# A change to a kernel

A Trainium2 kernel in raw Bass for eight cores. Each change is traced through the code before it is run; then its result is given, and at the end why.

## The inputs

From the reference program:

~~~python
D_MODEL = 1024
BATCH = 8
SEQ = 8192
DEPTH = 1
DEC_BATCH = 16
DEC_SEQ = 32
PAST_LEN = 2048
CHUNK = 64
SGU_CHUNK = 128
N_SGU_HEADS = 4
SGU_WIDTH = D_MODEL // 2
SGU_HEAD_DIM = SGU_WIDTH // N_SGU_HEADS
N_CONV_GROUPS = 4
CONV_WIDTH = D_MODEL // 2
CONV_K = 3
MIX_WIDTH = SGU_WIDTH + CONV_WIDTH
IN_PROJ = 2 * SGU_WIDTH + 3 * CONV_WIDTH
N_MEM = 256
N_MEM_HEADS = 4
MEM_HEAD_DIM = D_MODEL // N_MEM_HEADS
D_FF = -(-8 * D_MODEL // (3 * 256)) * 256
ALPHA = (2.0 * DEPTH) ** 0.25
BETA = (8.0 * DEPTH) ** -0.25
LN_EPS = 1e-5
kernel_name = 'hybrid_sgu_shortconv_memxattn_step'
def setup_inputs(seed: int = 0) -> dict:
    key = jax.random.key(seed)
    ks = iter(jax.random.split(key, 40))
    nrm = lambda shape, scale: jax.random.normal(next(ks), shape, jnp.float32) * scale
    gain = lambda shape: 1.0 + nrm(shape, 0.01)
    L = DEPTH
    return {
        'x_prompt': nrm((BATCH, SEQ, D_MODEL), 1.0),
        'x_sample': nrm((DEC_BATCH, DEC_SEQ, D_MODEL), 1.0),
        'cache_mem_k': nrm((L, DEC_BATCH, N_MEM, N_MEM_HEADS, MEM_HEAD_DIM), 1.0),
        'cache_mem_v': nrm((L, DEC_BATCH, N_MEM, N_MEM_HEADS, MEM_HEAD_DIM), BETA),
        'state_conv': nrm((L, DEC_BATCH, CONV_K - 1, CONV_WIDTH), 1.0),
        'mem_prompt': nrm((BATCH, N_MEM, D_MODEL), 1.0),
        'w_in': nrm((L, D_MODEL, IN_PROJ), D_MODEL ** -0.5),
        'sgu_ln_g': gain((L, N_SGU_HEADS, SGU_HEAD_DIM)),
        'sgu_ln_b': nrm((L, N_SGU_HEADS, SGU_HEAD_DIM), 0.01),
        'w_s': nrm((L, N_SGU_HEADS, SGU_CHUNK, SGU_CHUNK), SGU_CHUNK ** -0.5),
        'b_s': gain((L, N_SGU_HEADS, SGU_CHUNK)),
        'w_conv': nrm((L, CONV_K, CONV_WIDTH), CONV_K ** -0.5),
        'w_out': nrm((L, MIX_WIDTH, D_MODEL), BETA * MIX_WIDTH ** -0.5),
        'ln_mix_g': gain((L, D_MODEL)),
        'ln_mix_b': nrm((L, D_MODEL), 0.01),
        'w_q': nrm((L, D_MODEL, D_MODEL), D_MODEL ** -0.5),
        'w_mem_k': nrm((L, D_MODEL, D_MODEL), D_MODEL ** -0.5),
        'w_mem_v': nrm((L, D_MODEL, D_MODEL), BETA * D_MODEL ** -0.5),
        'w_mem_o': nrm((L, D_MODEL, D_MODEL), BETA * D_MODEL ** -0.5),
        'ln_mem_g': gain((L, D_MODEL)),
        'ln_mem_b': nrm((L, D_MODEL), 0.01),
        'w_gate': nrm((L, D_MODEL, D_FF), D_MODEL ** -0.5),
        'w_up': nrm((L, D_MODEL, D_FF), D_MODEL ** -0.5),
        'w_down': nrm((L, D_FF, D_MODEL), BETA * D_FF ** -0.5),
        'ln_ffn_g': gain((L, D_MODEL)),
        'ln_ffn_b': nrm((L, D_MODEL), 0.01),
    }
~~~

## The kernel

This version passes the check below. Parts that the changes do not touch are left out, as marked.

~~~python
import contextlib
import numpy as np
import concourse.bass as bass
import concourse.mybir as mybir
from concourse.bass_utils import run_bass_kernel_spmd
F32 = mybir.dt.float32
BF16 = mybir.dt.bfloat16
FP16 = mybir.dt.float16
AF = mybir.ActivationFunctionType
ALU = mybir.AluOpType
AX = mybir.AxisListType
D = 1024
# ... lines 13 to 15 left out
NCORES = 8
# ... lines 17 to 47 left out
        self.dma = stream is not None
# ... lines 49 to 51 left out
        self.size = size
# ... lines 53 to 60 left out
class Sched:
# ... lines 62 to 71 left out
    def op(self, eng, fn, cost, key, reads=(), writes=(), dwrites=(), dma=None, size=0):
# ... lines 73 to 89 left out
        if dma is not None and dma in self.stream_last:
# ... lines 91 to 234 left out
    def emit(self, final_wait_eng="sync"):
# ... lines 236 to 266 left out
        with contextlib.ExitStack() as st:
            sems = {e: st.enter_context(nc.semaphore("s_" + e)) for e in COMPUTE}
            dsems = {s: st.enter_context(nc.semaphore("d_" + s)) for s in self.stream_cnt}
# ... lines 270 to 297 left out
def c_dve(n, psum=False):
    return ((146 if psum else 64) + n) / 960.0 + (0.0 if psum else 0.08)
def c_act(n, ptrs=0):
    return 0.162 + n * 0.000844 + 0.093 * ptrs
def c_pool(n):
    return 0.25 + 0.0021 * n
def c_pe(n, k=1):
    return k * max(0.058, 0.00042 * n)
def build(NT):
# ... lines 307 to 310 left out
    def din(name, shape, dt=F32):
        return nc.dram_tensor(name, shape, dt, kind="ExternalInput").ap()
    def dout(name, shape, dt=F32):
        return nc.dram_tensor(name, shape, dt, kind="ExternalOutput").ap()
# ... lines 315 to 330 left out
    w_mo = din("w_mem_o", [D, D])
# ... lines 332 to 338 left out
    mk_o = dout("mem_k_prompt", [256, D])
    mv_o = dout("mem_v_prompt", [256, D])
# ... lines 341 to 349 left out
    midx = {n: i for i, n in enumerate(mnames)}
    wscM = nc.dram_tensor("wscM", [len(mnames), 128, 2048], BF16, kind="Internal").ap()
# ... lines 352 to 354 left out
    with contextlib.ExitStack() as st:
        def T(name, shape, dt):
            return st.enter_context(nc.sbuf_tensor(name, shape, dt))
        RM = 5
        RF = 4
        mring = [T("mring%d" % i, [128, 2048], BF16) for i in range(RM)]
        fring = [T("fring%d" % i, [128, 2048], FP16) for i in range(RF)]
        stg = T("stg", [128, 3840], F32)
        xres = [T("xres%d" % i, [128, 4, D], F32) for i in range(2)]
        xT = T("xT", [128, 8, 512], BF16)
        mixT = T("mixT", [128, 8, 512], BF16)
# ... lines 366 to 368 left out
        x2T = T("x2T", [128, 8, 512], FP16)
# ... lines 370 to 372 left out
        vb = T("vb", [128, 4, 512], BF16)
        xin = T("xin", [128, 512], F32)
        acc = T("acc", [128, 512], F32)
        tb = T("tb", [128, 512], F32)
# ... lines 377 to 388 left out
        identb = T("identb", [128, 128], BF16)
        identh = T("identh", [128, 128], FP16)
# ... lines 391 to 408 left out
        S = Sched(nc, 8)
        B = {}
        def buf(name):
            if name not in B:
                B[name] = Buf(name)
            return B[name]
        def bufs(*names):
            return [buf(n) for n in names]
        def alias(new, old):
            ops = []
            for o in old:
                ops.extend(o.writers)
                ops.extend(o.readers)
                ops.extend(o.prev)
            for n in new:
                n.readers.extend(ops)
        KEY = [0.0]
        SPAN = [0.0, 1.0, 0.0, 1.0]
        def span(base, length, total):
            SPAN[0], SPAN[1], SPAN[2], SPAN[3] = base, length, 0.0, total
            KEY[0] = base
        def op(eng, fn, cost, reads=(), writes=(), dwrites=(), dma=None, size=0, dk=0.0):
            if eng == "tensor":
                SPAN[2] += cost
                KEY[0] = SPAN[0] + SPAN[1] * min(1.0, SPAN[2] / SPAN[3])
            return S.op(eng, fn, cost, KEY[0] + dk, reads, writes, dwrites, dma, size)
        def ld(fn, reads, writes, stream, size, dk=-0.04, dwrites=()):
            return op("sync", fn, 0.07, reads, writes, dwrites, stream, size, dk)
        nleases = {"F": 0, "M": 0}
        def lease(kind):
            nleases[kind] += 1
            return Lease(kind, nleases[kind] - 1)
        def bk(L):
            return banks[L.bank]
# ... lines 443 to 459 left out
        def gl(fn, writes, stream, size=1000):
# ... lines 461 to 478 left out
        L = lease("M")
# ... lines 480 to 483 left out
        L = lease("M")
# ... lines 485 to 490 left out
        L = lease("M")
# ... lines 492 to 500 left out
        L = lease("M")
        def f(e, L=L):
            for h in range(4):
                e.matmul(bk(L)[:, h * 128:(h + 1) * 128], lhsT=cx[0][:, h * 128:(h + 1) * 128], rhs=tb[:, h * 128:(h + 1) * 128],
                         start=(h == 0), stop=False, skip_group_check=True)
            return e.matmul(bk(L)[:, :], lhsT=sg[1][0:1, 0:128], rhs=sg[0][0:1, :], start=False, stop=True, skip_group_check=True)
        op("tensor", f, 2.0, reads=bufs("cx0", "tb", "sg0", "sg1"), writes=[L])
        op("vector", lambda e, L=L: e.tensor_copy(out=Bsb[:].rearrange("p h i -> p (h i)"), in_=bk(L)[:]), 0.7, reads=[L], writes=bufs("Bsb"))
        L = lease("M")
        def f(e, L=L):
            for h in range(4):
                e.matmul(bk(L)[:, h * 64:(h + 1) * 64], lhsT=cx[0][0:64, h * 128:(h + 1) * 128], rhs=acc[0:64, h * 64:(h + 1) * 64],
                         start=(h == 0), stop=False, skip_group_check=True)
            return e.matmul(bk(L)[:, 0:256], lhsT=sg[1][0:1, 0:128], rhs=sg[1][0:1, 128:384], start=False, stop=True, skip_group_check=True)
        op("tensor", f, 2.0, reads=bufs("cx0", "acc", "sg1", "sg1x"), writes=[L])
        op("vector", lambda e, L=L: e.tensor_copy(out=Bss[:].rearrange("p h i -> p (h i)"), in_=bk(L)[:, 0:256]), 0.5, reads=[L], writes=bufs("Bss"))
        alias(bufs("cxh0"), bufs("cx0"))
        alias(bufs("cxh1"), bufs("cx1"))
        sctr = [0]
        cctr = [0]
        stg_slots = [(stg[:, 0:1024], bufs("in0")), (stg[:, 1024:2048], bufs("in1"))]
        for i in range(3):
            stg_slots.append((snaps[i][:], bufs("sn%d" % (2 * i), "sn%d" % (2 * i + 1))))
        def stage(src, a):
            i = sctr[0] % 5
            sctr[0] += 1
            ap, bl = stg_slots[i]
            view = ap[:, 0:a * src.shape[2]].rearrange("p (a n) -> p a n", a=a)
            ld(lambda e: e.dma_start(out=view, in_=src), (), bl, "sl%d" % i, a * src.shape[2] * 512)
            return view, bl
        def cast(dst, src, reads, dwrites, n=1024, scale=None):
            cctr[0] += 1
            if cctr[0] % 2 or scale is not None:
                sc = 1.0 if scale is None else scale
                op("scalar", lambda e: e.activation(out=dst, in_=src, func=AF.Copy, scale=sc), c_act(n), reads=reads, dwrites=dwrites)
            else:
                op("vector", lambda e: e.tensor_copy(out=dst, in_=src), c_dve(n), reads=reads, dwrites=dwrites)
        def krows(w, r0, nk, c0, n):
            return w[r0:r0 + nk * 128, c0:c0 + n].rearrange("(k p) n -> p k n", p=128)
        msrc = {}
        for k in range(2):
            msrc["v%d" % k] = [krows(w_in, k * 512 + j * 256, 2, 512, 512) for j in range(2)]
            for n in range(2):
                for nm, w in (("o", w_out), ("mk", w_mk), ("mv", w_mv), ("q", w_q)):
                    msrc["%s%d%d" % (nm, n, k)] = [krows(w, k * 512 + j * 256, 2, n * 512, 512) for j in range(2)]
        for m in range(4):
# ... lines 547 to 558 stand in the diff
                for j in range(2):
# ... lines 560 to 573 stand in the diff
            nb = src.shape[1] // 128
            def f(e):
                v = bk(L)[:].bitcast(dt)
                for c in range(nb):
                    r = e.transpose(v[:, c * SP:(c + 1) * SP], src[:, c * 128:(c + 1) * 128], idt[0:SP, 0:SP])
                return r
# ... lines 580 to 583 left out
        def nx16():
            i = xctr[0] % NX16
            xctr[0] += 1
            return x16[i], buf("x16_%d" % i)
        hflat = hT[:].rearrange("p k t -> p (k t)").bitcast(BF16)
        xflat = Xb[:].rearrange("p k t -> p (k t)").bitcast(BF16)
        x2flat = x2T[:].rearrange("p k t -> p (k t)").bitcast(BF16)
        memT = Tb[:].rearrange("p a k t -> p (a k t)").bitcast(BF16)[:, 0:2048].rearrange("p (k t) -> p k t", k=8)
        KT = x2flat[:, 0:2048].rearrange("p (k t) -> p k t", k=8)
        VT = x2flat[:, 2048:4096].rearrange("p (k t) -> p k t", k=8)
        WqT = hflat[:, 0:8192].rearrange("p (k t) -> p k t", k=8)
        pc = [hflat[:, 8192:10240], xflat[:, 0:2048]]
# ... lines 596 to 609 stand in the diff
                            v = bk(L)[:].bitcast(BF16)
                            for d2 in range(2):
                                for r in range(4):
                                    d = dp * 2 + d2
                                    x = e.transpose(v[:, (d2 * 4 + r) * 128:(d2 * 4 + r + 1) * 128],
                                                    t[:, r * 512 + d * 128:r * 512 + (d + 1) * 128], identb[:])
                            return x
                        op("tensor", f, 0.5, reads=[b, buf("identb")], writes=[L])
                        op("scalar", lambda e, L=L, dh=dh, dp=dp, rh=rh: e.activation(
# ... lines 619 to 636 stand in the diff
                for r in range(4):
                    L = lease("M")
                    def f(e, L=L, r=r):
                        if w == 0:
                            for hh in range(2):
                                for dc in range(2):
                                    x = e.matmul(bk(L)[:, hh * 256:(hh + 1) * 256],
                                                 lhsT=WqT[:, (n * 2 + hh) * 2 + dc, (kh * 4 + r) * 128:(kh * 4 + r + 1) * 128],
                                                 rhs=KT[:, (n * 2 + hh) * 2 + dc, :], start=(hh == 0 and dc == 0), stop=(dc == 1),
                                                 skip_group_check=True)
                        else:
                            h = kh * 2 + r // 2
                            mc = r % 2
# ... lines 650 to 655 left out
                    dstp = pc[pi][:, r * 512:(r + 1) * 512]
                    if cctr[0] % 2:
                        op("scalar", lambda e, L=L, dstp=dstp: e.activation(out=dstp, in_=bk(L)[:], func=AF.Copy), c_act(512),
                           reads=[L], dwrites=bufs("pc%d" % pi))
                    else:
                        op("vector", lambda e, L=L, dstp=dstp: e.tensor_copy(out=dstp, in_=bk(L)[:]), c_dve(512, True),
                           reads=[L], dwrites=bufs("pc%d" % pi))
                return pc[pi], buf("pc%d" % pi)
            for wi, (nm, dst, b_d, out) in enumerate((("mk", KT, "KT", mk_o), ("mv", VT, "VT", mv_o))):
                xx = [nx16() for mc in range(2)]
                for n in range(2):
                    t0, b0 = mload("%s%d0" % (nm, n))
                    t1, b1 = mload("%s%d1" % (nm, n))
                    for mc in range(2):
                        L = lease("M")
                        for tt, bb, k0 in ((t0, b0, 0), (t1, b1, 4)):
                            def f(e, L=L, tt=tt, k0=k0, mc=mc):
                                for k in range(4):
                                    r = e.matmul(bk(L)[:], lhsT=memT[:, k0 + k, mc * 128:(mc + 1) * 128],
                                                 rhs=tt[:, k * 512:(k + 1) * 512], start=(k0 + k == 0), stop=(k0 + k == 7))
                                return r
                            op("tensor", f, c_pe(512, 4), reads=[bb, buf("memT%d" % mc)], writes=[L])
                        ot, bo = ((acc, "acc"), (tb, "tb"))[mc]
                        op("scalar", lambda e, L=L, ot=ot: e.activation(out=ot[:], in_=bk(L)[:], func=AF.Copy), c_act(512),
                           reads=[L], writes=bufs(bo))
                        ld(lambda e, ot=ot, mc=mc, n=n, out=out: e.dma_start(
                            out=out[mc * 128:(mc + 1) * 128, n * 512:(n + 1) * 512], in_=ot[:]), bufs(bo), (), "okv%d" % mc, 262144)
                        op("vector", lambda e, L=L, x=xx[mc][0], n=n: e.tensor_copy(out=x[:, n * 512:(n + 1) * 512], in_=bk(L)[:]),
                           c_dve(512, True), reads=[L], dwrites=[xx[mc][1]])
                for mc in range(2):
                    tr8(xx[mc][0], xx[mc][1], 128, identb, buf("identb"), dst[:, :, mc * 128:(mc + 1) * 128],
                        bufs("%s%d" % (b_d, mc)), "M", BF16)
            for w in range(2):
                for n in range(2):
                    for kh in range(2):
                        ap, b = fold(w, n, kh)
                        nme = "%s%d%d" % ("ag"[w], n, kh)
                        ld(lambda e, ap=ap, nme=nme: e.dma_start(out=wscM[midx[nme]], in_=ap), [b], bufs("W" + nme),
                           "pc%d" % ((pctr[0] - 1) % 2), 524288)
# ... lines 695 to 722 stand in the diff
            alias([buf(n) for n in hbufs()], bufs("WqT", "pc0"))
            alias([buf("X_%d" % p) for p in range(6)], bufs("pc1"))
            alias([buf("x2_%d_%d" % (k, s)) for k in range(2) for s in range(4)], bufs("KT0", "KT1", "VT0", "VT1"))
            alias(bufs("T1", "T2", "T4"), bufs("memT0", "memT1"))
            alias([buf("fr%d" % i) for i in range(RF)], bufs("wmo"))
# ... lines 728 to 743 left out
        def fload(src, names):
            ap, nm = fslot()
# ... lines 746 to 748 left out
            dst = ap[:, 0:n]
            if len(src.shape) == 3:
                dst = dst.rearrange("p (a n) -> p a n", a=src.shape[1])
            ld(lambda e: e.dma_start(out=dst, in_=src), bufs(*names), bufs(nm), nm, n * 256)
            return ap, buf(nm)
        def ffirst(units, n, dram, name):
            ap, nm = fslot()
            for src, a, dst, scale in units:
                v, bl = stage(src, a)
# ... lines 758 to 760 left out
        def gpiece(p, F, kh, first):
# ... lines 762 to 768 left out
            for mat, w in ((0, w_gate), (1, w_up)):
                src = krows(w, kh * 512, 4, F * 1408 + p * 256, n)
# ... lines 771 to 773 left out
        def dpiece(kh, nh, cg, first):
# ... lines 775 to 781 left out
            for c in range(0, nk, 2):
                a = min(2, nk - c)
                src = krows(w_down, (kh * 11 + cg * 4 + c) * 128, a, nh * 512, 512)
# ... lines 785 to 787 left out
        def sum_unit(kind, a, b, key):
# ... lines 789 to 806 left out
            def tt(d, x, y, o, rd, wr):
                op("vector", lambda e: e.tensor_tensor(out=v[:, d, :], in0=v[:, x, :], in1=v[:, y, :], op=o), 0.45, reads=rd, writes=wr)
            b0, b1, b2, b3 = [buf("su%d_%d" % (i, q)) for q in range(4)]
# ... lines 810 to 824 left out
        def ctx(pos):
            c = Ctx()
            c.smp, c.SP, c.ns, c.last = False, 128, 4, pos == NPOS - 1
            c.xr, c.xrn = xres[pos % 2], "xr%d" % (pos % 2)
            c.xT, c.xTn, c.mixT, c.mxn, c.vb, c.vbn, c.x2T, c.x2n = xT, "xT", mixT, "mx", vb, "vb", x2T, "x2"
# ... lines 830 to 837 stand in the diff
        CS.xT, CS.xTn = m3[:, 0:512].rearrange("p (k t) -> p k t", k=8), "xTS"
        CS.mixT, CS.mxn = m3[:, 512:1024].rearrange("p (k t) -> p k t", k=8), "mxS"
        PTs = [CS.mixT, m3[:, 1024:1536].rearrange("p (k t) -> p k t", k=8)]
        CS.vb, CS.vbn = m3[:, 1536:2048].rearrange("p (s d) -> p s d", s=1), "vbS"
        m4 = mring[4][:].bitcast(FP16)
        CS.x2T, CS.x2n = m4[:, 0:512].rearrange("p (k t) -> p k t", k=8), "x2S"
        hS = m4[:, 512:1920].rearrange("p (k t) -> p k t", k=22)
        DS = Bss[:].rearrange("p h i -> p (h i)").bitcast(FP16)[:, 0:256].rearrange("p (k t) -> p k t", k=4)
        CS.rows = xs
        CS.col = 4
        def xrb(c, s):
            return bufs("%s_%d_0" % (c.xrn, s), "%s_%d_1" % (c.xrn, s))
        def ln_stats(li, c, s, n):
# ... lines 851 to 857 stand in the diff
            m = mvl[li]
            bm, br, bn = bufs("mvl%d_%d" % (li, i), "rsl%d_%d" % (li, i), "nml%d_%d" % (li, i))
            op("vector", lambda e: e.bn_aggr(out=m[0:SP, i, 0:2], in_=stl[li][0:SP, i, :]), 0.2, reads=bufs("stl%d_%d" % (li, i)), writes=[bm])
            op("vector", lambda e: e.tensor_scalar(out=m[0:SP, i, 2:3], in0=m[0:SP, i, 1:2], scalar1=EPS, scalar2=None, op0=ALU.add), 0.16,
               reads=[bm], writes=[br])
            op("gpsimd", lambda e: e.tensor_tensor(out=m[0:SP, i, 3:4], in0=m[0:SP, i, 2:3], in1=mhalf[0:SP, 0:1], op=ALU.pow), 1.2,
               reads=[br, buf("mhalf")], writes=[br])
            if li < 2:
                op("vector", lambda e: e.scalar_tensor_tensor(out=xv, in0=xv, scalar=m[0:SP, i, 0:1], in1=lng[li][0:SP, :],
                                                              op0=ALU.subtract, op1=ALU.mult), 1.4,
                   reads=bx + [bm] + bufs("lng%d" % li), writes=bx)
# ... lines 869 to 881 stand in the diff
            op("scalar", lambda e: e.activation(out=xv, in_=xv, func=AF.Identity, scale=m[0:SP, i, 3:4], bias=m[0:SP, i, 4:5]),
               c_act(1024, 2), reads=bx + [br, bn], writes=bx)
            op("gpsimd", lambda e: e.tensor_tensor(out=xv, in0=xv, in1=lng[li][0:SP, :], op=ALU.mult), c_pool(1024),
               reads=bx + bufs("lng%d" % li), writes=bx)
            op("gpsimd", lambda e: e.tensor_tensor(out=xv, in0=xv, in1=lnb[li][0:SP, :], op=ALU.add), c_pool(1024),
               reads=bx + bufs("lnb%d" % li), writes=bx)
        def resid_ln(L, c, s, n, li):
            x = c.xr[0:c.SP, s, n * 512:(n + 1) * 512]
            bx = bufs("%s_%d_%d" % (c.xrn, s, n))
# ... lines 891 to 893 left out
        def proj(names, c, s, n, li):
            L = lease("M")
            SP = c.SP
            for j, (t, b) in enumerate(names):
                def f(e, t=t, j=j):
                    for k in range(4):
                        r = e.matmul(bk(L)[0:SP, :], lhsT=c.mixT[:, j * 4 + k, s * SP:(s + 1) * SP], rhs=t[:, k * 512:(k + 1) * 512],
                                     start=(j == 0 and k == 0), stop=(j == 1 and k == 3))
                    return r
# ... lines 903 to 923 left out
        def front(c):
            smp, SP, ns = c.smp, c.SP, c.ns
            subs = range(ns)
            Tn = SP * ns
            for s in subs:
# ... lines 929 to 939 stand in the diff
                   xrb(c, s), "%s_%d" % (c.xrn, s), 524288, dk=0.2)
            def xb(s):
                return bufs("%s_%d" % (c.xTn, s))
            xall = [buf("%s_%d" % (c.xTn, s)) for s in subs]
            pv = yield ["v0", "v1"]
            for s in subs:
                L = lease("M")
                for j in range(2):
                    def f(e, L=L, s=s, j=j):
                        for k in range(4):
                            r = e.matmul(bk(L)[0:SP, :], lhsT=c.xT[:, j * 4 + k, s * SP:(s + 1) * SP], rhs=pv[j][0][:, k * 512:(k + 1) * 512],
                                         start=(j == 0 and k == 0), stop=(j == 1 and k == 3))
                        return r
# ... lines 953 to 966 left out
                def f(e, L=L, s=s, R4=R4, out=None):
                    for h in range(4):
                        hs = slice(h * 128, (h + 1) * 128)
                        r = e.activation(out=c.vb[0:SP, s, hs] if out is None else out[0:SP, hs], in_=bk(L)[0:SP, hs], func=AF.Identity,
                                         scale=R4[0:SP, 1, h:h + 1], bias=R4[0:SP, 2, h:h + 1])
                    return r
# ... lines 973 to 989 left out
                    def f(e, L=L, j=j):
                        for k in range(j * 4, j * 4 + 4):
                            r = e.matmul(bk(L)[:, 0:Tn], lhsT=tm[:, k * 256 + off:k * 256 + off + 128], rhs=c.xT[:, k, 0:Tn],
                                         start=(k == 0), stop=(k == 7))
                        return r
# ... lines 995 to 1022 left out
                def f(e, L=L, m=m):
                    for s in subs:
                        r = e.matmul(bk(L)[:, s * SP:(s + 1) * SP], lhsT=c.vb[0:SP, s, m * 128:(m + 1) * 128], rhs=WT[0:SP, m, :],
                                     start=(s == 0), stop=True, skip_group_check=True)
                    return r
# ... lines 1028 to 1038 left out
            if smp or c.last:
                nr = 4 if smp else 2
                src = halo_s if smp else halo_p
                L = lease("M")
                op("tensor", lambda e, L=L: [e.transpose(bk(L)[0:nr, m * 128:(m + 1) * 128], src[:, m, 0:nr], identf[:]) for m in range(4)][-1],
                   0.5, reads=[buf(("halos%d" if smp else "halo%d") % m) for m in range(4)] + bufs("identf"), writes=[L])
                op("scalar", lambda e, L=L: e.activation(out=xin[0:nr, :], in_=bk(L)[0:nr, :], func=AF.Copy), c_act(512), reads=[L], writes=bufs("xin"))
                ld(lambda e: e.dma_start(out=cvs_o if smp else cvp_o, in_=xin[0:nr, :]), bufs("xin"), (), "ocv", 4096)
            for n in range(2):
                po = yield ["o%d0" % n, "o%d1" % n]
# ... lines 1049 to 1055 stand in the diff
                got = [mload(n) for n in want[0]]
                assert all(w == want[0] for w in want)
                want = [next_or_none(g, got) for g in gens]
        def next_or_none(g, got):
            try:
                return g.send(got)
# ... lines 1062 to 1067 stand in the diff
                    L = lease("M")
                    for j in range(2):
                        def f(e, L=L, s=s, j=j, pa=pa):
                            for k in range(4):
                                r = e.matmul(bk(L)[:, :], lhsT=c.xT[:, j * 4 + k, s * 128:(s + 1) * 128], rhs=pa[j][0][:, k * 512:(k + 1) * 512],
                                             start=(j == 0 and k == 0), stop=(j == 1 and k == 3))
                            return r
# ... lines 1075 to 1080 stand in the diff
                    proj(pg, c, s, n, 1)
                    if n == 1:
                        ln_tail(1, c, s)
        def finish(c, s, dst):
            ln_tail(2, c, s)
            ld(lambda e: e.dma_start(out=dst, in_=c.xr[0:c.SP, s, :]), xrb(c, s), (), "y%s_%d" % (c.xrn, s), 524288, dk=0.5)
# ... lines 1087 to 1100 left out
        def ffn(c):
# ... lines 1102 to 1185 left out
            def resid(L, s, n, first):
                x = c.xr[:, s, n * 512:(n + 1) * 512]
                bx = bufs("%s_%d_%d" % (c.xrn, s, n))
# ... lines 1189 to 1194 left out
            dst = yp[c.pos * 512:(c.pos + 1) * 512, :]
# ... lines 1196 to 1207 left out
                        def f(e, L=Ls[j], ft=ft, opnd=opnd, nc_=nc_, cg=cg, fresh=fresh):
                            for c in range(nc_):
                                r = e.matmul(bk(L)[:], lhsT=opnd[c][0], rhs=ft[:, c * 512:(c + 1) * 512],
                                             start=(fresh and cg == 0 and c == 0), stop=(cg == 2 and c == nc_ - 1), skip_group_check=True)
                            return r
# ... lines 1213 to 1251 left out
        def gated(Lg, Lu, w, dst, hb, shape=None):
# ... lines 1253 to 1263 left out
        def ffn_plain(c, cs, first):
            x2b = [[buf("x2_%d_%d" % (k, s)) for s in range(4)] for k in range(2)]
            for p in range(6):
# ... lines 1267 to 1270 left out
                for F in range(2):
                    L = {}
                    for kh in range(2):
# ... lines 1274 to 1278 left out
                                def f(e, L=L[(mat, fi)], ft=ft, kh=kh, o=mat * n + fi * 128, n=n):
                                    for k in range(4):
                                        r = e.matmul(bk(L)[:], lhsT=ft[:, k * 2 * n + o:k * 2 * n + o + 128], rhs=x2T[:, kh * 4 + k, :],
                                                     start=(kh == 0 and k == 0), stop=(kh == 1 and k == 3))
                                    return r
                                op("tensor", f, c_pe(512, 4), reads=[bf] + x2b[kh], writes=[L[(mat, fi)]])
                        if cs is not None:
                            def f(e, ft=ft, F=F, kh=kh, n=n, nf=nf, Ls=Ls):
                                for mat in range(2):
                                    for fi in range(nf):
                                        c0 = ((mat * 2 + F) * nf + fi) * 64
                                        for k in range(4):
                                            o = k * 2 * n + mat * n + fi * 128
                                            r = e.matmul(bk(Ls)[:, c0:c0 + 64], lhsT=ft[:, o:o + 128], rhs=cs.x2T[:, kh * 4 + k, :],
                                                         start=(F == 0 and kh == 0 and mat == 0 and fi == 0 and k == 0), stop=(k == 3),
                                                         skip_group_check=True)
# ... lines 1295 to 1301 left out
            dst = yp[c.pos * 512:(c.pos + 1) * 512, :]
# ... lines 1303 to 1311 left out
                            def f(e, L=Lt[s], ft=ft, kh=kh, cg=cg, nk=nk, s=s):
                                for k in range(nk):
                                    r = e.matmul(bk(L)[:], lhsT=hT[:, kh * 11 + cg * 4 + k, s * 128:(s + 1) * 128], rhs=ft[:, k * 512:(k + 1) * 512],
                                                 start=(kh == 0 and cg == 0 and k == 0), stop=(kh == 1 and cg == 2 and k == nk - 1))
                                return r
# ... lines 1317 to 1319 left out
                            def f(e, L=Ls, ft=ft, kh=kh, cg=cg, nk=nk):
                                for k in range(nk):
                                    r = e.matmul(bk(L)[0:64, :], lhsT=hS[:, kh * 11 + cg * 4 + k, :], rhs=ft[:, k * 512:(k + 1) * 512],
                                                 start=(kh == 0 and cg == 0 and k == 0), stop=(kh == 1 and cg == 2 and k == nk - 1))
                                return r
# ... lines 1325 to 1328 left out
                    resid_ln(Ls, cs, 0, nh, 2)
            for s in range(4):
                finish(c, s, dst[s * 128:(s + 1) * 128, :])
            if cs is not None:
                finish(cs, 0, ys)
# ... lines 1334 to 1345 stand in the diff
        xts = [buf("X_%d" % p) for p in range(6)] + bufs("T1", "T2", "T4")
        alias(bufs("frX", "frT"), xts + bufs("pc1", "memT0", "memT1"))
        for pos in range(NPOS):
            if pos < NPLAIN:
                span(pos, 1.0, 114.0 + (45.0 if pos == 0 else 0.0))
                ffn_plain(C[pos], CS if pos == 0 else None, pos == 0)
            else:
                span(pos, 1.0, FW)
# ... lines 1354 to 1360 stand in the diff
            if pos == NPLAIN - 1:
                alias([buf(nm) for ap, nm in stg_f], [buf("su%d" % i) for i in range(3)] + [buf("su%d_%d" % (i, q)) for i in range(3) for q in range(4)])
                alias(xts, bufs("frX", "frT"))
                alias([buf("sn%d" % i) for i in range(6)], [])
# ... lines 1365 to 1372 stand in the diff
                alias(bufs("mr4"), bufs("x2S_0_0", "x2S_1_0") + [buf("hS_%d" % p) for p in range(6)])
                MS[0] = [0, 1, 2, 3, 4]
                mctr[0] = 0
        S.plan()
        S.emit()
# ... lines 1378 to 1414 left out
def run(inputs, NT):
# ... lines 1416 to 1418 left out
    R = res.results
    y_prompt = np.stack([R[c]["y_prompt"] for c in range(NCORES)]).reshape(NCORES, NT * 512, D)
    y_sample = np.concatenate([R[c]["y_sample"].reshape(2, 32, D) for c in range(NCORES)], axis=0)
    mk = np.stack([R[c]["mem_k_prompt"].reshape(256, 4, 256) for c in range(NCORES)])[None]
    mv = np.stack([R[c]["mem_v_prompt"].reshape(256, 4, 256) for c in range(NCORES)])[None]
# ... lines 1424 to 1427 left out
    return tuple(np.ascontiguousarray(o.astype(np.float32)) for o in outs)
def kernel(**inputs):
    return run(inputs, 16)
~~~

## The check

Each version is built for the chip and then run in the instruction-level simulator with its race detector on. The run must end, and the outputs must be finite and agree with the reference within bounds. A version can fail by a data race, a semaphore race, a deadlock, NaN or inf, wrong values, a read of memory that it has not written, or a refusal by the build. The simulator fills memory that was never written with NaN and refuses most reads of bytes that still belong to an earlier tile.

## Change 1, to the kernel above

~~~diff
--- before.py
+++ after.py
@@ -547,12 +547,13 @@
             msrc["x%d" % m] = [krows(w_in, 0, 8, 2048 + m * 128, 128), krows(w_in, 0, 8, 1536 + m * 128, 128)]
             msrc["b%d" % m] = [krows(w_in, 0, 8, 1024 + m * 128, 128), krows(w_in, 0, 8, m * 128, 128)]
         mctr = [0]
-        MS = [[0, 1, 3]]
+        MS = [[0, 1, 3, 5]]
+        MAP = [r[:] for r in mring] + [stg[:, 2048:3072].bitcast(BF16)]
         have = set()
         def mload(name):
             i = MS[0][mctr[0] % len(MS[0])]
             mctr[0] += 1
-            t = mring[i]
+            t = MAP[i]
             b = buf("mr%d" % i)
             if name in msrc and name not in have:
                 have.add(name)
@@ -560,14 +561,14 @@
                     wide = name[0] in "xb"
                     v, bl = stage(msrc[name][j], 8 if wide else 2)
                     if wide:
-                        dst = t[:].rearrange("p (k n) -> p k n", n=256)[:, :, j * 128:(j + 1) * 128]
+                        dst = t.rearrange("p (k n) -> p k n", n=256)[:, :, j * 128:(j + 1) * 128]
                     else:
                         dst = t[:, j * 1024:(j + 1) * 1024].rearrange("p (a n) -> p a n", a=2)
                     cast(dst, v, bl, [b])
                 if name in midx:
-                    ld(lambda e: e.dma_start(out=wscM[midx[name]], in_=t[:]), [b], bufs("W" + name), "mw%d" % i, 524288, dk=0.3)
+                    ld(lambda e: e.dma_start(out=wscM[midx[name]], in_=t), [b], bufs("W" + name), "mw%d" % i, 524288, dk=0.3)
             else:
-                ld(lambda e: e.dma_start(out=t[:], in_=wscM[midx[name]]), bufs("W" + name), [b], "mr%d" % i, 524288)
+                ld(lambda e: e.dma_start(out=t, in_=wscM[midx[name]]), bufs("W" + name), [b], "mr%d" % i, 524288)
             return t, b
         def tr8(src, sbuf_, SP, idt, ib, dst, dbufs, kind, dt):
             L = lease(kind)
@@ -596,14 +597,24 @@
         def wmo(c):
             return fring[c // 2][:].bitcast(BF16)[:, (c % 2) * 1024:(c % 2 + 1) * 1024]
         def memory():
+            qS = CS.vb[:, 0, :].rearrange("p (k t) -> p k t", k=8)
             for mc in range(2):
                 v, bl = stage(memp[mc * 128:(mc + 1) * 128, :].rearrange("(a p) n -> p a n", a=1), 1)
                 xx, bx = nx16()
                 cast(xx.rearrange("p (a n) -> p a n", a=1), v, bl, [bx])
                 tr8(xx, bx, 128, identb, buf("identb"), memT[:, :, mc * 128:(mc + 1) * 128], bufs("memT%d" % mc), "M", BF16)
+            Lq = lease("M")
             for rh in range(2):
                 for dh in range(2):
                     t, b = mload("q%d%d" % (dh, rh))
+                    def f(e, t=t, rh=rh, dh=dh):
+                        for d in range(4):
+                            for r in range(4):
+                                x = e.matmul(bk(Lq)[:, (dh * 4 + d) * 64:(dh * 4 + d + 1) * 64], lhsT=t[:, r * 512 + d * 128:r * 512 + (d + 1) * 128],
+                                             rhs=CS.xT[:, rh * 4 + r, 0:64], start=(rh == 0 and dh == 0 and d == 0 and r == 0),
+                                             stop=(rh == 1 and r == 3), skip_group_check=True)
+                        return x
+                    op("tensor", f, 16 * 0.06, reads=[b] + bufs("xTS_0"), writes=[Lq])
                     for dp in range(2):
                         L = lease("M")
                         def f(e, L=L, t=t, dp=dp):
@@ -619,18 +630,23 @@
                             out=WqT[:, dh * 4 + dp * 2:dh * 4 + dp * 2 + 2, rh * 512:(rh + 1) * 512],
                             in_=bk(L)[:].bitcast(BF16).rearrange("p (d r) -> p d r", d=2), func=AF.Copy, scale=1.0 / 16.0),
                            c_act(1024), reads=[L], dwrites=bufs("WqT"))
+            op("scalar", lambda e: e.activation(out=qS, in_=bk(Lq)[:].rearrange("p (k t) -> p k t", k=8), func=AF.Copy, scale=1.0 / 16.0),
+               c_act(512), reads=[Lq], writes=bufs("vbS_0"))
             for c in range(8):
                 v, bl = stage(w_mo[c * 128:(c + 1) * 128, :].rearrange("(a p) n -> p a n", a=1), 1)
                 cast(wmo(c).rearrange("p (a n) -> p a n", a=1), v, bl, bufs("wmo"))
             pctr = [0]
             def load_kv(q, wi):
                 src = (ck, cv)[wi][q - 1]
-                dst, b_d = ((KT, "KT"), (VT, "VT"))[wi]
+                got = []
                 for mc in range(2):
                     v, bl = stage(src[mc * 128:(mc + 1) * 128, :].rearrange("(a p) n -> p a n", a=1), 1)
                     x1_, bx = nx16()
                     cast(x1_.rearrange("p (a n) -> p a n", a=1), v, bl, [bx])
-                    tr8(x1_, bx, 128, identb, buf("identb"), dst[:, :, mc * 128:(mc + 1) * 128], bufs("%s%d" % (b_d, mc)), "M", BF16)
+                    got.append((x1_, bx))
+                    if wi == 0:
+                        tr8(x1_, bx, 128, identb, buf("identb"), KT[:, :, mc * 128:(mc + 1) * 128], bufs("KT%d" % mc), "M", BF16)
+                return got
             def fold(w, n, kh):
                 pi = pctr[0] % 2
                 pctr[0] += 1
@@ -695,28 +711,35 @@
             for q in (1, 2):
                 load_kv(q, 0)
                 for n in range(2):
-                    pa = [fold(0, n, kh) for kh in range(2)]
                     L = lease("M")
-                    for j in range(2):
-                        def f(e, L=L, j=j, pa=pa):
-                            for k in range(4):
-                                r = e.matmul(bk(L)[0:64, :], lhsT=CS.xT[:, j * 4 + k, 0:64], rhs=pa[j][0][:, k * 512:(k + 1) * 512],
-                                             start=(j == 0 and k == 0), stop=(j == 1 and k == 3))
-                            return r
-                        op("tensor", f, c_pe(512, 4), reads=[pa[j][1], buf("xTS_0")], writes=[L])
+                    def f(e, L=L, n=n):
+                        for hh in range(2):
+                            for dc in range(2):
+                                k = (n * 2 + hh) * 2 + dc
+                                r = e.matmul(bk(L)[0:64, hh * 256:(hh + 1) * 256], lhsT=qS[:, k, :], rhs=KT[:, k, :],
+                                             start=(hh == 0 and dc == 0), stop=(dc == 1), skip_group_check=True)
+                        return r
+                    op("tensor", f, 0.43, reads=bufs("vbS_0", "KT0", "KT1"), writes=[L])
                     softmax(L, 64, q - 1, PTs[q - 1][:, n * 4:(n + 1) * 4, :], [buf("mxS_%d_%d" % (n * 4 + k, q - 1)) for k in range(4)])
+            Lo = lease("M")
+            for q in (1, 2):
+                got = load_kv(q, 1)
+                for mc in range(2):
+                    def f(e, x=got[mc][0], mc=mc, q=q):
+                        for d in range(8):
+                            r = e.matmul(bk(Lo)[:, d * 64:(d + 1) * 64], lhsT=x[:, d * 128:(d + 1) * 128], rhs=PTs[q - 1][:, (d // 2) * 2 + mc, :],
+                                         start=(q == 1 and mc == 0 and d == 0), stop=(q == 2 and mc == 1), skip_group_check=True)
+                        return r
+                    op("tensor", f, 8 * 0.06, reads=[got[mc][1]] + [buf("mxS_%d_%d" % (h * 2 + mc, q - 1)) for h in range(4)], writes=[Lo])
+            op("scalar", lambda e: e.activation(out=CS.xT, in_=bk(Lo)[:].rearrange("p (k t) -> p k t", k=8), func=AF.Copy),
+               c_act(512), reads=[Lo], writes=bufs("xTS_0"))
             Ln = [lease("M") for n in range(2)]
-            for q in (1, 2):
-                load_kv(q, 1)
-                for n in range(2):
-                    for j in range(2):
-                        ap, b = fold(1, n, j)
-                        def f(e, L=Ln[n], j=j, ap=ap, q=q):
-                            for k in range(4):
-                                r = e.matmul(bk(L)[0:64, :], lhsT=PTs[q - 1][:, j * 4 + k, :], rhs=ap[:, k * 512:(k + 1) * 512],
-                                             start=(q == 1 and j == 0 and k == 0), stop=(q == 2 and j == 1 and k == 3))
-                            return r
-                        op("tensor", f, c_pe(512, 4), reads=[b] + [buf("mxS_%d_%d" % (j * 4 + k, q - 1)) for k in range(4)], writes=[Ln[n]])
+            for n in range(2):
+                def f(e, L=Ln[n], n=n):
+                    for d in range(8):
+                        r = e.matmul(bk(L)[0:64, :], lhsT=CS.xT[:, d, 0:64], rhs=wmo(d)[:, n * 512:(n + 1) * 512], start=(d == 0), stop=(d == 7))
+                    return r
+                op("tensor", f, c_pe(512, 8), reads=bufs("xTS_0", "wmo"), writes=[Ln[n]])
             for n in range(2):
                 resid_ln(Ln[n], CS, 0, n, 1)
             ln_tail(1, CS, 0)
@@ -830,8 +853,10 @@
             c.rows = xp[pos * 512:(pos + 1) * 512, :]
             c.col = 0
             c.pos = pos
+            c.late = False
             return c
         CS = Ctx()
+        CS.late = False
         CS.smp, CS.SP, CS.ns, CS.last = True, 64, 1, False
         CS.xr, CS.xrn = mring[2][:].bitcast(F32).rearrange("p (s d) -> p s d", s=1), "xrS"
         m3 = lng[2][:].bitcast(BF16)
@@ -851,7 +876,18 @@
             i = c.col + s
             op("vector", lambda e: e.bn_stats(out=stl[li][0:c.SP, i, n * 6:(n + 1) * 6], in_=c.xr[0:c.SP, s, n * 512:(n + 1) * 512]),
                c_dve(512), reads=bufs("%s_%d_%d" % (c.xrn, s, n)), dwrites=bufs("stl%d_%d" % (li, i)))
-        def ln_tail(li, c, s):
+        def ln_out(li, c, s):
+            SP = c.SP
+            xv = c.xr[0:SP, s, :]
+            bx = xrb(c, s)
+            xx, bxx = nx16()
+            dt, idt, ib = ((BF16, identb, "identb"), (FP16, identh, "identh"))[li]
+            x6 = xx[0:SP, :].bitcast(dt)
+            op("scalar", lambda e: e.activation(out=x6, in_=xv, func=AF.Copy), c_act(1024), reads=bx, writes=[bxx])
+            dst = (c.xT, c.x2T)[li][:, :, s * SP:(s + 1) * SP]
+            db = bufs("%s_%d" % (c.xTn, s)) if li == 0 else bufs("%s_0_%d" % (c.x2n, s), "%s_1_%d" % (c.x2n, s))
+            tr8(x6, bxx, SP, idt, buf(ib), dst, db, "M", dt)
+        def ln_tail(li, c, s, defer=False):
             SP, i = c.SP, c.col + s
             xv = c.xr[0:SP, s, :]
             bx = xrb(c, s)
@@ -869,13 +905,8 @@
                 op("vector", lambda e: e.scalar_tensor_tensor(out=xv, in0=xv, scalar=m[0:SP, i, 3:4], in1=lnb[li][0:SP, :],
                                                               op0=ALU.mult, op1=ALU.add), 1.38,
                    reads=bx + [br] + bufs("lnb%d" % li), writes=bx)
-                xx, bxx = nx16()
-                dt, idt, ib = ((BF16, identb, "identb"), (FP16, identh, "identh"))[li]
-                x6 = xx[0:SP, :].bitcast(dt)
-                op("scalar", lambda e: e.activation(out=x6, in_=xv, func=AF.Copy), c_act(1024), reads=bx, writes=[bxx])
-                dst = (c.xT, c.x2T)[li][:, :, s * SP:(s + 1) * SP]
-                db = bufs("%s_%d" % (c.xTn, s)) if li == 0 else bufs("%s_0_%d" % (c.x2n, s), "%s_1_%d" % (c.x2n, s))
-                tr8(x6, bxx, SP, idt, buf(ib), dst, db, "M", dt)
+                if not defer:
+                    ln_out(li, c, s)
                 return
             op("vector", lambda e: e.tensor_scalar(out=m[0:SP, i, 4:5], in0=m[0:SP, i, 0:1], scalar1=-1.0, scalar2=m[0:SP, i, 3:4],
                                                    op0=ALU.mult, op1=ALU.mult), 0.2, reads=[bm, br], writes=[bn])
@@ -929,11 +960,14 @@
                 if smp:
                     xx, bx = nx16()
                     bx = [bx]
+                elif c.pos < 2:
+                    i = c.pos * 4 + s
+                    xx, bx = fring[i // 2][:].bitcast(BF16)[:, (i % 2) * 1024:(i % 2 + 1) * 1024], bufs("frx%d" % i)
                 else:
                     xx = (Pbt[:], xin[:].bitcast(BF16), tb[:].bitcast(BF16), acc[:].bitcast(BF16))[s]
                     bx = bufs(*(("P0", "P1"), ("xin",), ("tb",), ("acc",))[s])
                 op("gpsimd", lambda e, s=s, xx=xx: e.dma_start(out=xx[0:SP, :], in_=c.rows[s * SP:(s + 1) * SP, :]), 0.55,
-                   writes=bx, dma="xc%d" % (4 if smp else s), size=524288 if not smp else 262144, dk=-0.4)
+                   writes=bx, dma="xc%d" % (8 if smp else c.pos * 4 + s if c.pos < 2 else s), size=524288 if not smp else 262144, dk=-0.4)
                 tr8(xx[0:SP, :], bx, SP, identb, buf("identb"), c.xT[:, :, s * SP:(s + 1) * SP], bufs("%s_%d" % (c.xTn, s)), "M", BF16)
             for s in subs:
                 ld(lambda e, s=s: e.dma_start(out=c.xr[0:SP, s, :], in_=c.rows[s * SP:(s + 1) * SP, :]), (),
@@ -1049,7 +1083,7 @@
                 for s in subs:
                     proj(po, c, s, n, 0)
             for s in subs:
-                ln_tail(0, c, s)
+                ln_tail(0, c, s, c.late)
         def co_run(gens):
             want = [next(g) for g in gens]
             while want[0] is not None:
@@ -1062,6 +1096,9 @@
             except StopIteration:
                 return None
         def attention(c):
+            scores(c)
+            output(c)
+        def scores(c):
             for n in range(2):
                 pa = [mload("a%d%d" % (n, k)) for k in range(2)]
                 for s in range(4):
@@ -1075,6 +1112,7 @@
                         op("tensor", f, c_pe(512, 4), reads=[pa[j][1]] + bufs("%s_%d" % (c.xTn, s)), writes=[L])
                     softmax(L, 128, None, c.mixT[:, n * 4:(n + 1) * 4, s * 128:(s + 1) * 128],
                             [buf("%s_%d_%d" % (c.mxn, n * 4 + k, s)) for k in range(4)])
+        def output(c):
             for n in range(2):
                 pg = [mload("g%d%d" % (n, k)) for k in range(2)]
                 for s in range(4):
@@ -1334,12 +1372,26 @@
         LEAD = 0.2
         MW, FW = 78.0, 100.0
         NPLAIN = min(3, NPOS)
-        span(-2.6, 2.3, 190.0)
+        PW = 225.0
+        M1A = -0.3
+        span(-2.6, 2.3, PW)
         C = [ctx(p) for p in range(NPOS)]
-        co_run([front(C[0]), front(CS)])
+        C1 = C[1]
+        C1.late = True
+        C1.xT, C1.xTn = hflat[:, 0:4096].rearrange("p (k t) -> p k t", k=8), "xT1"
+        C1.vb, C1.vbn = hflat[:, 4096:6144].rearrange("p (s d) -> p s d", s=4), "vb1"
+        C1.mixT, C1.mxn = x2flat[:, 0:4096].rearrange("p (k t) -> p k t", k=8), "mx1"
+        co_run([front(C[0]), front(CS), front(C1)])
+        alias(bufs("WqT", "pc0"), bufs(*["%s_%d" % (n, s) for n in ("xT1", "vb1") for s in range(4)]))
+        alias(bufs("KT0", "KT1", "VT0", "VT1"), [buf("mx1_%d_%d" % (k, s)) for k in range(8) for s in range(4)])
+        alias(bufs("wmo"), bufs(*["frx%d" % i for i in range(8)]))
+        C1.xT, C1.xTn, C1.mixT, C1.mxn = xT, "xT", mixT, "mx"
         memory()
         S.fhold = nleases["M"]
-        attention(C[0])
+        scores(C[0])
+        for s in range(4):
+            ln_out(0, C1, s)
+        output(C[0])
         S.mfree = nleases["M"]
         alias(bufs("lng2"), bufs("xTS_0", "vbS_0") + [buf("mxS_%d_%d" % (k, q)) for k in range(8) for q in range(2)])
         ln_consts(2)
@@ -1354,7 +1406,9 @@
                 ffn(C[pos])
             if pos == 0:
                 S.fbig = nleases["F"]
-                alias(bufs("su0", "su1", "su2"), bufs("in0", "in1"))
+                alias(bufs("su0", "su1", "su2"), bufs("in0", "in1", "mr5"))
+                MS[0] = [0, 1, 3]
+                mctr[0] = 0
                 units = [("g", p, k) for p in range(6) for k in range(4)] + [("d", 0, k) for k in range(11)]
                 for n, u in enumerate(units):
                     sum_unit(u[0], u[1], u[2], 1.0 + 1.8 * n / len(units))
@@ -1365,8 +1419,11 @@
                 FS[0] = fbase + stg_f
                 fctr[0] = 0
             if pos + 1 < NPOS:
-                span(pos - LEAD, 1.0, MW)
-                co_run([front(C[pos + 1])])
+                if pos > 0:
+                    span(pos - LEAD, 1.0, MW)
+                    co_run([front(C[pos + 1])])
+                else:
+                    span(M1A, 0.8, 32.0)
                 attention(C[pos + 1])
             if pos == 0:
                 alias(bufs("mr2"), xrb(CS, 0))
~~~

### Trace

1. The diff in order.
 - `MS` gains slot 5; `MAP` maps it to `stg[:, 2048:3072]` as BF16. `mload` uses APs, with streams "mr5" and "mw5".
 - `memory()`: `qS` over `CS.vb`; new bank `Lq`; `load_kv` returns the cast tiles and transposes only for K.
 - Sample scores from `qS` and `KT`; value sums in `Lo`; then `CS.xT` times `wmo`.
 - `late` flags; `ln_out` split from `ln_tail`.
 - `front`: x of positions 0 and 1 staged in `fring` as "frx0".."frx7", streams "xc0".."xc8".
 - `attention` split into `scores` and `output`.
 - Driver: C1 joins the first `co_run` with views of `hflat` and `x2flat`; aliases; then `C1.xT, C1.xTn, C1.mixT, C1.mxn = xT, "xT", mixT, "mx"`.
 - `su` aliases "mr5", `MS` returns to three slots, and position 1 skips its front.

2. Slot 5. 1024 F32 columns are 2048 BF16 columns, the shape of a ring slot. Columns 2048 to 3071 lie outside "in0" and "in1" (0 to 2047) and inside 3840. The `su` buffers take "mr5" into their alias before `sum_unit`, and `MS[0] = [0, 1, 3]` precedes the later loads. Closed for the printed users.

3. `Lq`. Does a start flag wipe a sibling? Only rh=0, dh=0, d=0, r=0 starts. Chunk d=1 then finds clear bits and overwrites, and rh=1 adds. The last columns are (4+3)*64 to 511, inside one 2 KiB bank. The Trainium skill's PSUM page describes this idiom: first flag once per bank, disjoint columns. Operands: `t[:, r*512+d*128...]` is rows rh*4+r, columns dh*4+d of w_q, against `CS.xT[:, rh*4+r]`. That gives q transposed, scaled by 1/16 on evacuation. Sound.

4. Sample scores. k=(n*2+hh)*2+dc runs 0 to 7 and matches KT; hh=1 starts on clear bits. `qS` is written under "vbS_0" and read under it. Sound.

5. Values. `Lo` chunk d uses head d//2 and `PTs` index (d//2)*2+mc, the index that `fold` uses as h*2+mc. Start falls only at q=1, mc=0, d=0; the other three tiles add. The result goes to `CS.xT` under "xTS_0", and `wmo(d)` supplies rows d*128. `load_kv` holds two tiles, as the `xx` list of the mk loop does. Sound.

6. Staging. i = pos*4+s runs 0..7, slots 0..3, halves 0 and 1: eight distinct halves. `alias(bufs("wmo"), ...)` puts w_mem_o behind them. Sample stream 8 is apart from 0..7. Closed.

7. C1's private views. xT1 takes hflat 0..4095, vb1 4096..6143, both in WqT's 0..8191; mx1 takes the 4096 columns of KT and VT. The aliases cover them by name. By name the plan is complete.

8. When is `c.xT` evaluated? `S.op` receives a function of `e`, and the bodies call `bk(L)`, which reads `L.bank`. Tracing ends with `S.plan()` then `S.emit()`, so the bodies run after planning. In `front` the body is `def f(e, L=L, s=s, j=j)` with `lhsT=c.xT[:, j * 4 + k, s * SP:(s + 1) * SP]`: L, s and j are bound as defaults, `c` is not. At emission `C1.xT` is already the shared `xT`. By contrast `tr8(..., c.xT[...], ...)` passes its destination as an argument, evaluated at tracing, so C1's transposes write hflat.

9. Follow C1, s=0. The transposed x of rows 512..639 lands in hflat 0..4095 under "xT1_0". The v matmul waits for that name but reads `xT`, which holds C0's rows 0..127. The conv body `rhs=c.xT[:, k, 0:Tn]` does the same. Likewise `proj` has `lhsT=c.mixT[...]` in a body, so C1's mix projection reads the shared `mixT`. Position 1 is computed from the wrong input whatever the schedule; tracked names and emitted addresses no longer agree.

10. Does that also leave accesses unordered? The reads of `xT` come out largely ordered by luck. C0's v matmuls precede C1's in trace order and have waited for C0's copies. `ln_out` for C0 needs o10 and o11, load indices 12 and 13 in a four-slot ring, whose reuse waits for C1's conv matmuls on indices 8 and 9.

11. The writes into `mixT` in `front` are in left-out lines. The printed elementwise body in `front`, `out=c.vb[0:SP, s, hs] if out is None else out[0:SP, hs]`, takes its destination from `c` at emission. If the mix writes have that form, C1's results go to the shared `mixT` while recorded as "mx1_k_s". C0's `proj` reads the same bytes on TensorE under "mx_k_s". C0's first projection needs only o00 and o01 (indices 10 and 11, reusing 6 and 7), so nothing makes it wait for C1's last group, nor C1's write for C0's reads. The engines are unsynchronised without a semaphore, so that pair is a race. If the destination were bound early, only wrong values would remain.

12. Remaining places. `ln_out(0, C1, s)` binds `dst` at tracing, after the reassignment, and follows `scores(C[0])`, whose "xT_s" reads it waits for. `scores` and `output` for C1 want the shared buffers, which they get.

13. Weighing. Certain from printed lines: C1's front reads C0's operands, so the version cannot give correct outputs. The detector would speak before any comparison, and late-bound accesses to `mixT` under the wrong name are the likely first report. Finite wrong values are the close alternative, since the mix writes themselves are not visible. Forecast: a data race on the shared `mixT`/`xT`.

Verdict before the run: it fails with a data race (chance of passing: 5 in 100).

### Result

The version failed with a data race.

~~~text
RaceCondition: Single-core race (core 0)
WRITE(mixT) without proper synchronization with prior op READ(mixT) which is PE instruction #598, but this WRITE is only synchronized with PE instructions through #582.
Prior Instruction I-740 :  PE Matmult out=[dt.float32@bank2_set:[[512, 128], [1, 512]]] in=[dt.bfloat16@stg_set+5632:[[7680, 128], [1, 512]], dt.bfloat16@mixT_set+3584:[[4096, 128], [1, 128]]] start_tensor_calc=False stop_tensor_calc=True tile_size=(128, 128) tile_position=(0, 0)  update:S[s_tensor]++1
Current Instruction I-24908 : DVE TensorTensor out=[dt.bfloat16@mixT_set+3584:[[4096, 128], [1, 512]]] in=[dt.float32@bank4_set:[[512, 128], [1, 512]], dt.float32@acc_set:[[512, 128], [1, 512]]] op=AluOpType.mult  update:S[s_vector]++1
~~~

## Trying a fix

Steps 8, 9 and 11 hold: PE #598 reads mixT+3584 from slot 5 (stg+5632), and I-24908, likely C1's mix write, is ordered only through PE #582. Front's bodies need an unchanged context. Also, C1's printed `bn_stats` overwrites C0's "stl0_s" half before `bn_aggr`; it needs separate storage.

~~~diff
--- before.py
+++ after.py
@@ -874,4 +874,6 @@
             return bufs("%s_%d_0" % (c.xrn, s), "%s_%d_1" % (c.xrn, s))
         def ln_stats(li, c, s, n):
+            if c.late:
+                li = 2
             i = c.col + s
             op("vector", lambda e: e.bn_stats(out=stl[li][0:c.SP, i, n * 6:(n + 1) * 6], in_=c.xr[0:c.SP, s, n * 512:(n + 1) * 512]),
@@ -894,5 +896,6 @@
             m = mvl[li]
             bm, br, bn = bufs("mvl%d_%d" % (li, i), "rsl%d_%d" % (li, i), "nml%d_%d" % (li, i))
-            op("vector", lambda e: e.bn_aggr(out=m[0:SP, i, 0:2], in_=stl[li][0:SP, i, :]), 0.2, reads=bufs("stl%d_%d" % (li, i)), writes=[bm])
+            sl = 2 if c.late else li
+            op("vector", lambda e: e.bn_aggr(out=m[0:SP, i, 0:2], in_=stl[sl][0:SP, i, :]), 0.2, reads=bufs("stl%d_%d" % (sl, i)), writes=[bm])
             op("vector", lambda e: e.tensor_scalar(out=m[0:SP, i, 2:3], in0=m[0:SP, i, 1:2], scalar1=EPS, scalar2=None, op0=ALU.add), 0.16,
                reads=[bm], writes=[br])
@@ -1386,5 +1389,5 @@
         alias(bufs("KT0", "KT1", "VT0", "VT1"), [buf("mx1_%d_%d" % (k, s)) for k in range(8) for s in range(4)])
         alias(bufs("wmo"), bufs(*["frx%d" % i for i in range(8)]))
-        C1.xT, C1.xTn, C1.mixT, C1.mxn = xT, "xT", mixT, "mx"
+        C1 = C[1] = ctx(1)
         memory()
         S.fhold = nleases["M"]
~~~

The front keeps its private context until emission, while later code gets a fresh shared one, so addresses match the tracked names. C1's mix statistics use the four stl[2] columns, idle until the FFN, and C0's halves survive. No storage is added. The risk is scratch in left-out lines that C0 and C1 might share across a yield, or a scheduling deadlock; a pass is more likely than not. Chance of passing: 72 in 100.

The patched version passed the check.

The run confirms the patched version under this check; it was not run on a chip. `C1 = C[1] = ctx(1)` cures the fault and keeps the early front and its private views. The stats hunks were not tested alone. "C1's printed `bn_stats` overwrites C0's "stl0_s" half" is likely only: the definition is printed, but its call from the mix projection is in left-out lines. No printed place of the same kind remains.

## Why change 1 failed

The deciding rule comes from the code: a body looks up a context's attributes at emission, a buffer name is taken at tracing, so the attributes that bodies read from a context without binding them have to keep, until `S.emit()`, the values they had when the names were taken. Before the change no context was rebound after its front, so names and addresses agreed.

A second rule covers the statistics hunks: fronts that run together need separate storage for values held across a `yield`. `c.col = 0` gives both the same columns. Whether they collided is not shown by a run.

A chip would be harmed by the first fault: the Trainium skill's overview page calls unsynchronised access to the same memory a real hazard, and C1's matmuls would also read C0's `xT`. No chip was run.

The trace in hindsight. The forecast was right. Step 8 decided it, by separating bodies evaluated at emission from arguments evaluated at tracing, and step 11 named the pair, C1's mix write against C0's first projection. Step 11 rested on left-out lines for the form of the mix writes ("If the mix writes have that form"); the reported DVE write to `mixT` bears out that they land there, though the writing line itself is not printed. Step 9's wrong operands were not reported, and the patched version does not have them, since the context that the front holds is never rebound. Step 10's ordering of C0's `ln_out` write to `xT` behind C1's reads was not tested. The trace did not consider the statistics columns that both fronts index through `c.col`; the patched version separates them.

To carry over. When a kernel defers operation bodies to emission, and a change reassigns attributes of a context object after tracing with it, check every body that reads those attributes without binding them. The emitted address must match the buffer name recorded for dependencies.
